# A change to a kernel

A Trainium2 kernel in Tile. Each change is traced through the code before it is run; then its result is given, and at the end why.

## The inputs

From the reference program:

~~~python
D_MODEL = 1024
BATCH = 1
SEQ = 256
DEPTH = 2
GRID_W = 64
CTX_LEN = 256
HEAD_DIM = 64
A_HEADS = 6
A_KV_HEADS = 2
WINDOW = 128
B_HEADS = 4
NA_ROWS = 8
NA_COLS = 16
C_HEADS = 6
C_KV_HEADS = 2
MIX_WIDTH = (A_HEADS + B_HEADS + C_HEADS) * HEAD_DIM
Q_BLOCK = 128
ROPE_BASE = 10000.0
N_EXPERTS = 16
N_EXPERT_GROUPS = 4
TOP_K = 2
D_EXPERT = 512
EXPERT_BLOCK = 512
N_MOD = 6
LN_EPS = 1e-6
QK_EPS = 1e-6
NEG_INF = -1e30
DEEPNORM_ALPHA = (2 * DEPTH) ** 0.25
DEEPNORM_BETA = (8 * DEPTH) ** -0.25
PROJ_SIZES = (A_HEADS * HEAD_DIM, A_KV_HEADS * HEAD_DIM, A_KV_HEADS * HEAD_DIM,
              B_HEADS * HEAD_DIM, B_HEADS * HEAD_DIM, B_HEADS * HEAD_DIM,
              C_HEADS * HEAD_DIM, C_KV_HEADS * HEAD_DIM, C_KV_HEADS * HEAD_DIM)
PROJ_WIDTH = sum(PROJ_SIZES)
VALUE_SLOTS = (2, 5, 8)
kernel_name = 'hybrid_dit_parallel_heads_grouped_moe'
_drawn_inputs = setup_inputs
def setup_inputs(seed: int = 0) -> dict:
    key = jax.random.key(seed)
    ks = jax.random.split(key, 21)
    nrm = jax.random.normal
    f32 = jnp.float32
    col_scale = np.concatenate([np.full((s,), DEEPNORM_BETA if i in VALUE_SLOTS else 1.0, np.float32)
                                for i, s in enumerate(PROJ_SIZES)])
    return {
        'x': nrm(ks[0], (BATCH, SEQ, D_MODEL), f32),
        'c': nrm(ks[1], (BATCH, D_MODEL), f32),
        'ctx': nrm(ks[2], (BATCH, CTX_LEN, D_MODEL), f32),
        'c_ctx': nrm(ks[3], (D_MODEL,), f32),
        'w_in': nrm(ks[4], (DEPTH, D_MODEL, PROJ_WIDTH), f32) * (D_MODEL ** -0.5) * jnp.asarray(col_scale),
        'w_out': nrm(ks[5], (DEPTH, MIX_WIDTH, D_MODEL), f32) * (MIX_WIDTH ** -0.5 * DEEPNORM_BETA),
        'sink': 0.5 * nrm(ks[6], (DEPTH, A_HEADS), f32),
        'rpb': 0.1 * nrm(ks[7], (DEPTH, B_HEADS, 2 * NA_ROWS - 1, 2 * NA_COLS - 1), f32),
        'q_gain': 1.0 + 0.05 * nrm(ks[8], (DEPTH, HEAD_DIM), f32),
        'k_gain': 1.0 + 0.05 * nrm(ks[9], (DEPTH, HEAD_DIM), f32),
        'w_ada': nrm(ks[10], (DEPTH, D_MODEL, N_MOD * D_MODEL), f32) * (0.1 * D_MODEL ** -0.5),
        'b_ada': 0.01 * nrm(ks[11], (DEPTH, N_MOD * D_MODEL), f32),
        'ln1_g': 1.0 + 0.05 * nrm(ks[12], (DEPTH, D_MODEL), f32),
        'ln1_b': 0.01 * nrm(ks[13], (DEPTH, D_MODEL), f32),
        'ln2_g': 1.0 + 0.05 * nrm(ks[14], (DEPTH, D_MODEL), f32),
        'ln2_b': 0.01 * nrm(ks[15], (DEPTH, D_MODEL), f32),
        'w_router': nrm(ks[16], (D_MODEL, N_EXPERTS), f32) * (D_MODEL ** -0.5),
        'router_bias': 0.01 * nrm(ks[17], (N_EXPERTS,), f32),
        'w1': nrm(ks[18], (DEPTH, N_EXPERTS, D_MODEL, D_EXPERT), f32) * (D_MODEL ** -0.5),
        'w3': nrm(ks[19], (DEPTH, N_EXPERTS, D_MODEL, D_EXPERT), f32) * (D_MODEL ** -0.5),
        'w2': nrm(ks[20], (DEPTH, N_EXPERTS, D_EXPERT, D_MODEL), f32) * (D_EXPERT ** -0.5 * DEEPNORM_BETA),
    }
def setup_inputs(seed=0):
    import zlib
    import numpy as np
    out = dict(_drawn_inputs(seed))
    spreads = {}
    factors = {'sink': 38.277, 'rpb': 22.873, 'q_gain': 8.0, 'k_gain': 5.395}
    for name, (base, spread) in spreads.items():
        noise = np.random.default_rng([zlib.crc32(name.encode()), seed]).standard_normal(out[name].shape)
        drawn = base * np.exp(spread * noise) if base else spread * noise
        out[name] = jnp.asarray(drawn.astype(out[name].dtype))
    for name, factor in factors.items():
        out[name] = (out[name] * factor).astype(out[name].dtype)
    return out
~~~

## The kernel

This version passes the check below. Parts that the changes do not touch are left out, as marked.

~~~python
from contextlib import ExitStack
import numpy as np
import concourse.bass as bass
import concourse.tile as tile
from concourse import mybir
from concourse._compat import with_exitstack
F32 = mybir.dt.float32
F32R = mybir.dt.float32r
BF16 = mybir.dt.bfloat16
I32 = mybir.dt.int32
U32 = mybir.dt.uint32
AF = mybir.ActivationFunctionType
ALU = mybir.AluOpType
AX = mybir.AxisListType
PSUM = bass.MemoryType.PSUM
DRAM = bass.MemoryType.DRAM
P = 128
D = 1024
KT = 8
L = 2
NT_LAT = 2
GRID_W = 64
N_TOK = 512
HD = 64
NE = 16
DE = 512
CAP = (112, 64)
ALPHA = float((2 * L) ** 0.25)
EPS = 1e-6
NEG = -1e30
RPB_W = 127
BIG_TOK = 16384.0
RING_A = 3
ADA_EARLY = 2
RING_U = 4
RING_B = 3
DEPTH = 4
PACE = (5, 8)
A_ORDER = (0, 3, 1, 4, 2, 5)
CONSTS = {}
_off = 0
for _n, _w in (("ident", 128), ("bmask", 64), ("sel", 2), ("cosx", 128), ("sinx", 128), ("iota", 128),               ("ig", 4), ("ie", 16), ("aux", 4), ("tri", 128), ("maskA", 256), ("ones", 128)):
    if _n == "tri":
        N_KEEP = _off
    CONSTS[_n] = (_off, _w)
    _off += _w
N_CONST = _off
def const_blob():
    c = np.zeros((P, N_CONST), np.float32)
    def put(name, a):
        o, w = CONSTS[name]
        c[:, o:o + w] = a
# ... lines 53 to 68 left out
    put("ones", 1.0)
    put("aux", i[:, None] + P * np.arange(4)[None, :] - BIG_TOK)
    put("sel", (i[:, None] % 32 == np.arange(2)[None, :]).astype(np.float32))
    put("ig", np.arange(4))
# ... lines 73 to 75 left out
def layers(ctx: ExitStack, tc: tile.TileContext, x_in, x_ctx, c_in, w_in, w_out, w_ada, rows_in, lnv, sink, gains, rpbp,
           w_router, rbias, w1, w3, w2, consts, ln2c, bcol_in, out, dbg=None):
    nc = tc.nc
    V, S, G, T = nc.vector, nc.scalar, nc.gpsimd, nc.tensor
    def dump(name, ap):
        if dbg is not None and name in dbg:
            nc.sync.dma_start(dbg[name], ap)
    cpool = ctx.enter_context(tc.tile_pool(name="const", bufs=1))
    xpool = ctx.enter_context(tc.tile_pool(name="xs", bufs=1))
    ring = ctx.enter_context(tc.tile_pool(name="ring", bufs=RING_A))
    ringu = ctx.enter_context(tc.tile_pool(name="ringu", bufs=RING_U))
    wsp = ctx.enter_context(tc.tile_pool(name="wsp", bufs=3))
    sm = ctx.enter_context(tc.tile_pool(name="sm", bufs=6))
    dpool = ctx.enter_context(tc.tile_pool(name="dram", bufs=1, space=DRAM))
    cst = cpool.tile([P, N_KEEP], F32, name="cst")
    cT = cpool.tile([P, KT, 2], F32, name="cT")
    S.dma_start(cT, c_in)
    xs = xpool.tile([P, 4, D], F32, name="xs")
    nc.sync.dma_start(cst, consts[:, :N_KEEP])
    def cc(name):
        o, w = CONSTS[name]
        return cst[:, o:o + w]
# ... lines 98 to 100 left out
    cbf = cpool.tile([P, P + N_CONST - N_KEEP], BF16, name="cbf")
    G.tensor_copy(cbf[:, :P], ident)
    c2 = ringu.tile([P, 2048], F32, tag="wu", name="c2")[:, :N_CONST - N_KEEP]
    S.dma_start(c2, consts[:, N_KEEP:])
    G.tensor_copy(cbf[:, P:], c2)
    def cb(name):
        o, w = CONSTS[name]
        return cbf[:, P + o - N_KEEP:P + o - N_KEEP + w]
    identb = cbf[:, :P]
    identr = cpool.tile([P, P], F32R, name="identr")
# ... lines 111 to 113 left out
    sinkb = cpool.tile([P, L * 6], F32, name="sinkb")
    G.dma_start(sinkb, sink.partition_broadcast(P))
    nsink = cpool.tile([P, L * 6], F32, name="nsink")
    G.tensor_scalar(out=nsink, in0=sinkb, scalar1=-1.0, scalar2=None, op0=ALU.mult)
    gainb = cpool.tile([P, L, 4, HD], F32, name="gainb")
    G.dma_start(gainb.rearrange("p l f d -> p (l f d)"), gains.partition_broadcast(P))
    rbb = cpool.tile([P, NE], F32, name="rbb")
    G.dma_start(rbb, rbias.partition_broadcast(P))
    wr = cpool.tile([P, KT, NE], F32, name="wr")
    G.dma_start(wr, w_router)
    epsc = cpool.tile([P, 1], F32, name="epsc")
    V.memset(epsc, EPS)
    csil = cpool.tile([P, KT, 32], F32, name="csil")
    V.memset(csil, 0.0)
    S.activation(out=csil[:, :, 0:2], in_=cT, func=AF.Silu)
    lncol = cpool.tile([P, 2, KT], F32, name="lncol")
    G.dma_start(lncol, ln2c)
    zeros = cpool.tile([P, 128], F32, name="zeros")
    V.memset(zeros, 0.0)
    def zero_rows(a):
        n = a.shape[0] * a.shape[1] // (P * 128)
        return S.dma_start(a.rearrange("(p a) (b c) -> p (a b) c", p=P, c=128),
                           zeros[:, None, :].to_broadcast([P, n, 128]))
    def unit(src, pool=ring, tag="w"):
        t = pool.tile([P, 2048], F32, tag=tag, name="w")
        keep["unit"] = nc.sync.dma_start(t, src)
        return t
    def split_w(w, n=1024):
        h = wsp.tile([P, n], F32R, tag="wh", name="wh")
        lo = wsp.tile([P, n], F32R, tag="wl", name="wl")
        S.copy(h, w)
        V.tensor_tensor(out=lo, in0=w, in1=h.bitcast(F32), op=ALU.subtract)
        return h, lo
    def mm3(out_, ah, al, bh, bl, start, stop):
        T.matmul(out_, ah, bh, start=start, stop=False)
        T.matmul(out_, ah, bl, start=False, stop=False)
        T.matmul(out_, al, bh, start=False, stop=stop)
    def rsqrt(v, n):
        yi = sm.tile([P, n], I32, tag="rs_i", bufs=2, name="yi")
        V.tensor_scalar(out=yi, in0=v.bitcast(I32), scalar1=1, scalar2=None, op0=ALU.logical_shift_right)
        y = sm.tile([P, n], F32, tag="rs_y", bufs=2, name="y")
        V.tensor_scalar(out=y.bitcast(I32), in0=yi, scalar1=-1.0, scalar2=float(0x5F3759DF), op0=ALU.mult,
                        op1=ALU.add)
        for _ in range(3):
            a = sm.tile([P, n], F32, tag="rs_a", bufs=2, name="a")
            V.tensor_tensor(out=a, in0=y, in1=y, op=ALU.mult)
            b = sm.tile([P, n], F32, tag="rs_b", bufs=2, name="b")
            V.scalar_tensor_tensor(out=b, in0=a, scalar=-0.5, in1=v, op0=ALU.mult, op1=ALU.mult)
            y2 = sm.tile([P, n], F32, tag="rs_y", bufs=2, name="y2")
# ... lines 163 to 165 left out
    def stats(r):
        st = sm.tile([P, 2, 6], F32, tag="bnst", name="st")
        for j in range(2):
            V.bn_stats(out=st[:, j], in_=r[j])
        mv = sm.tile([P, 2], F32, tag="bnmv", name="mv")
        V.bn_aggr(out=mv, in_=st)
        sd = sm.tile([P, 1], F32, tag="sd", name="sd")
        S.activation(out=sd, in_=mv[:, 1:2], func=AF.Sqrt, bias=epsc)
        ve = sm.tile([P, 1], F32, tag="ve", name="ve")
        V.tensor_scalar(out=ve, in0=mv[:, 1:2], scalar1=EPS, scalar2=None, op0=ALU.add)
        def rstd():
            y = sm.tile([P, 1], F32, tag="ny", name="y")
            V.reciprocal(y, sd)
            a = sm.tile([P, 1], F32, tag="na", name="a")
            V.scalar_tensor_tensor(out=a, in0=y, scalar=y, in1=ve, op0=ALU.mult, op1=ALU.mult)
            V.tensor_scalar(out=a, in0=a, scalar1=-0.5, scalar2=1.5, op0=ALU.mult, op1=ALU.add)
            V.tensor_tensor(out=y, in0=y, in1=a, op=ALU.mult)
            nmr = sm.tile([P, 1], F32, tag="nmr", name="nmr")
            V.scalar_tensor_tensor(out=nmr, in0=mv[:, 0:1], scalar=-1.0, in1=y, op0=ALU.mult, op1=ALU.mult)
            return y, nmr
        return mv[:, 0:1], rstd
    def bcast(pool, src_row, name):
        t = pool.tile([P, D], F32, tag=name, name=name)
        G.dma_start(t.rearrange("p (g c) -> p g c", g=4), src_row)
        return t
    half = [slice(0, 512), slice(512, 1024)]
    toep = dpool.tile([L * 4, GRID_W, 7, GRID_W], F32, name="toep")
    def spread_bias(lh):
        tc.keep_in_program_order(S.dma_start(toep[lh].rearrange("q r k -> r q k"),
                    bass.AP(rpbp.tensor, (lh * 15 + 4) * RPB_W + 63, [[RPB_W, 7], [-1, GRID_W], [1, GRID_W]])))
    modd = [dpool.tile([4, P, 256], F32, name=f"modd{l}") for l in range(L)]
    def mod_row(l, v, r):
        return modd[l][v].rearrange("(g r) c -> r g c", r=32)[r].partition_broadcast(P)
    def ln_row(l, i):
        return lnv[l, i].rearrange("(g c) -> g c", g=4).partition_broadcast(P)
    ucol = [[cpool.tile([P, 2, KT], F32, name=f"ucol{l}{v}") for v in range(2)] for l in range(L)]
    def row_vec(l, v):
        t = adar.tile([P, 256], F32, tag="vec", name="vec")
        tc.keep_in_program_order(
            G.dma_start(t, rows_in[l, v].rearrange("(g c) -> g c", g=4).unsqueeze(1).broadcast_to([4, 32, 256])))
        return t
    def ada(l, v, ps, tag):
        base = row_vec(l, v)
        row = adar.tile([P, 256], F32, tag="row", name="row")
        for u in range(4):
            w = unit(w_ada[l, v, u])
            acc = ps().tile([P, 512], F32, tag=tag, name="ada")
# ... lines 213 to 223 left out
        if v < 2:
            acc = ps().tile([P, 512], F32, tag=tag, name="adat")
# ... lines 226 to 233 left out
        elif v == 4:
            g2 = adar.tile([P, 256], F32, tag="row2", name="g2", bufs=1)
            V.tensor_tensor(out=g2, in0=row, in1=row_vec(l, 6), op=ALU.mult)
            G.dma_start(modd[l][1], g2)
            b2 = adar.tile([P, 256], F32, tag="row2", name="b2", bufs=1)
# ... lines 239 to 243 left out
    ysum = [dpool.tile([n * P, D], F32, name=f"ysum{l}") for l, n in enumerate((4, 2))]
    first_units = []
    keep = {}
    adar = ctx.enter_context(tc.tile_pool(name="adar", bufs=2))
    bcol = adar.tile([P, 256], F32, tag="row2", name="bcol", bufs=1)[:, :2 * KT].rearrange("p (v k) -> p v k", v=2)
    S.dma_start(bcol, bcol_in)
    def ada_first(b, ps, tag, place):
        for v in (1, 0):
            w = place(w_ada[0, v, b])
            acc = ps.tile([P, 512], F32, tag=tag, name="ada")
# ... lines 254 to 258 left out
            row = adar.tile([P, 256], F32, tag="row", name="row")
            V.tensor_copy(row, acc[:, 0:256])
            acc = ps.tile([P, 512], F32, tag=tag, name="adat")
# ... lines 262 to 267 left out
    def ada_steps(ps, tag, todo):
        for a, v in todo:
            yield from ada(a, v, ps, tag)
            if (a, v) == (1, 1):
                fold_norm()
            yield
    def all_of(steps):
        for _ in steps:
            pass
    def fold_norm():
        sc, sh = ucol[1]
        t = sm.tile([P, 2, KT], F32, tag="fold", name="fold")
        V.tensor_tensor(out=t, in0=sc, in1=lncol[:, 1][:, None, :].to_broadcast([P, 2, KT]), op=ALU.mult)
        V.tensor_tensor(out=sh, in0=sh, in1=t, op=ALU.add)
        V.tensor_tensor(out=sc, in0=sc, in1=lncol[:, 0][:, None, :].to_broadcast([P, 2, KT]), op=ALU.mult)
    def pre_moe(l, sb, sr):
# ... lines 284 to 286 left out
        with ExitStack() as st, ExitStack() as su:
            with ExitStack() as sa:
                now = {}
                more_ada = ada_steps(lambda: now["ps"], "s", [(a, v) for a in range(l, L) for v in (range(2, 6) if a == l else range(ADA_EARLY))])
                ap_ = sa.enter_context(tc.tile_pool(name="attn", bufs=1, side="right"))
                qkt = {}
                vt = ap_.tile([P, 4, 512], F32, name="vt")
                wk = sa.enter_context(tc.tile_pool(name="wk", bufs=2, side="right"))
# ... lines 295 to 305 left out
                def evac(out_, in_):
                    nev[0] += 1
                    if nev[0] % 2:
                        S.copy(out_, in_)
                    else:
                        V.tensor_copy(out_, in_)
                class Bank:
                    def __init__(self, key):
                        self.grp, self.b, self.h0, self.h1 = banks[key]
                        self.nb = 1 if self.b < 2 else 2
                        self.nh = self.h1 - self.h0
                        self.o = None
                        self.nm = sm.tile([P, self.nb, self.nh], F32, tag="nm", name="nm", bufs=3)
                        self.z = sm.tile([P, self.nb, self.nh], F32, tag="z", name="z", bufs=3)
                def scores(ps, bk, h):
# ... lines 321 to 325 left out
                    s = ps.tile([P, 512], F32, tag="s", name="s")
# ... lines 327 to 338 left out
                    mx = sm.tile([P, 2], F32, tag="mx", name="mx")
# ... lines 340 to 347 left out
                    p_ = wk.tile([P, 512], F32, tag="p", name="p", bufs=3)
# ... lines 349 to 353 left out
                def values(ps, po, bk, h, p_):
# ... lines 355 to 357 left out
                    if bk.o is None:
                        bk.o = po.tile([P, 512], F32, tag="o", name="o")
                    tp = ps.tile([P, 512], F32, tag="s", name="ptp")
                    for k in range(4):
                        T.transpose(tp[:, k * P:(k + 1) * P], p_[:, k * P:(k + 1) * P], ident)
                    pt = wk.tile([P, 512], F32, tag="pt", name="pt", bufs=3)
# ... lines 364 to 372 left out
                    if bk.grp == "A":
                        es = sm.tile([P, nb, nh], F32, tag="es", name="es", bufs=2)
# ... lines 375 to 378 left out
                    rz = sm.tile([P, nb, nh], F32, tag="rz", name="rz", bufs=2)
# ... lines 380 to 385 left out
                def drain(ps, po, keep_n):
                    while len(pend) > keep_n:
                        values(ps, po, *pend.pop(0))
                def blocks(keys, depth):
                    for key in keys:
                        if key in banks:
                            bk = Bank(key)
                            for h in range(bk.h0, bk.h1):
                                pend.append((bk, h, scores(now["ps"], bk, h)))
                                drain(now["ps"], now["po"], depth)
                                yield
                wq = sa.enter_context(tc.tile_pool(name="wq", bufs=2, side="right"))
                u_hl = [[ringu.tile([P, 2048], F32, tag="wu", name="u").bitcast(F32R).rearrange("p (k c) -> p k c", k=KT)
                         for _ in range(2)] for r in range(2)]
                with ExitStack() as sp:
                    ctab = sp.enter_context(tc.tile_pool(name="ctab", bufs=1, side="right")).tile(
                        [P, 2, 4, HD], F32, name="ctab")
                    wp = sp.enter_context(tc.tile_pool(name="wp", bufs=2, side="right"))
                    pp = sp.enter_context(tc.tile_pool(name="pp", bufs=4, space=PSUM))
                    ps = sp.enter_context(tc.tile_pool(name="ps", bufs=3, space=PSUM))
                    po = sp.enter_context(tc.tile_pool(name="po", bufs=1, space=PSUM))
                    if l == 0:
                        early = [ap_.tile([P, 5120], F32, tag=tag, name="early") for tag in ("qkAB", "qkC")]
                        early = [t[:, u * 2048:u * 2048 + 2048] for t in early for u in range(2)]
                        def place(src):
                            if not early:
                                return unit(src)
                            t = early.pop(0)
                            nc.sync.dma_start(t, src)
                            return t
# ... lines 416 to 420 left out
                    def modulate(k2):
                        for r in range(2):
# ... lines 423 to 425 left out
                            tp = ps.tile([P, 512], F32, tag="s", name="xtp")
# ... lines 427 to 431 left out
                            uf = wp.tile([P, 512], F32, tag="wa", name="uf")
# ... lines 433 to 446 left out
                    def rope(src, t, h0, h1, ca, sn):
                        n = h1 - h0
                        sh = src[:, h0 * HD:h1 * HD]
                        t1 = wp.tile([P, 512], F32, tag="wa", name="t1")
                        t2 = wp.tile([P, 512], F32, tag="wb", name="t2")
# ... lines 452 to 460 left out
                    def finish(grp, t, src, lo, rs=None):
# ... lines 462 to 464 left out
                        if grp not in qkt:
                            qkt[grp] = ap_.tile([P, 10, N_TOK], F32R, tag="qkC" if grp == "C" else "qkAB",
# ... lines 467 to 485 left out
                        hl = wq.tile([P, 1280], F32R, tag="hl", name="hl")
# ... lines 487 to 500 left out
                        while a < n:
                            m = min(4, n - a)
                            tp = now["ps"].tile([P, 512], F32R, tag="s", name="qtp")
# ... lines 504 to 509 left out
                    def project(grp):
                        lo = lows[grp]
                        acc = [pp.tile([P, 512], F32, tag="pp", name=f"pj{t}") for t in range(4)]
# ... lines 513 to 531 left out
                        for t in range(4):
                            c = wq.tile([P, 512], F32, tag="wc", name="pc", bufs=4)
# ... lines 534 to 536 left out
                        if grp == "C":
                            ss = sm.tile([P, 4, 8], F32, tag="ss", name="ss", bufs=1)
                            if last:
                                V.memset(ss, 1.0)
                            for t in range(4):
                                sq = wp.tile([P, 512], F32, tag="wb", name="sq")
# ... lines 543 to 552 left out
                    def tidy():
                        if todo:
                            finish(*todo.pop(0))
# ... lines 556 to 583 left out
                with ExitStack() as sp:
                    wk2 = sp.enter_context(tc.tile_pool(name="wk2", bufs=1, side="right"))
                    ps = sp.enter_context(tc.tile_pool(name="ps_b", bufs=6, space=PSUM))
                    po = sp.enter_context(tc.tile_pool(name="po_b", bufs=2, space=PSUM))
                    o_hl = [ringu.tile([P, 2048], F32, tag="wu", name="o").bitcast(F32R).rearrange(
                        "p (x k c) -> p x k c", x=2, k=KT) for _ in range(n_out)]
                    bt = wk2.tile([P, 2, 4, 256], F32, name="bias")
# ... lines 591 to 612 left out
                    for t in range(n_out):
                        for a in range(0, KT, 4):
                            tp = ps.tile([P, 512], F32, tag="s", name="otp")
# ... lines 616 to 624 left out
                    if l > 0:
                        lg, lb = [wk2.tile([P, D], F32, name=f"lnb{i}") for i in range(2)]
# ... lines 627 to 631 left out
            rt = sr.enter_context(tc.tile_pool(name="rt", bufs=1, side="right"))
            bcp = st.enter_context(tc.tile_pool(name="bc", bufs=1, side="right"))
            tmp = st.enter_context(tc.tile_pool(name="tmp", bufs=2, side="right"))
            wos = su.enter_context(tc.tile_pool(name="wos", bufs=1))
            u2d = dpool.tile([n_out * P, D], F32, name=f"u2d{l}")
            aff = sm.tile([P, n_out, NE], F32, tag="aff", bufs=1, name="aff")
            mods = {}
            def load_mods(r):
                mods[r] = [bcast(bcp, mod_row(l, v, r), f"mod{v}") for v in range(3)]
# ... lines 641 to 644 left out
            pp = st.enter_context(tc.tile_pool(name="po", bufs=4, space=PSUM))
            pt2 = st.enter_context(tc.tile_pool(name="po2", bufs=2, space=PSUM))
            lgt = st.enter_context(tc.tile_pool(name="po3", bufs=1, space=PSUM)).tile([P, 512], F32, name="lgt")
            whl = []
            def w_half(kt):
                if kt % 2 == 0:
                    whl.append(unit(w_out[l, kt // 2]))
                w = whl[kt // 2][:, kt % 2 * 1024:kt % 2 * 1024 + 1024]
                if kt < 3:
                    return split_w(w)
                h = wos.tile([P, 1024], F32R, name=f"h{kt}")
                lo = wos.tile([P, 1024], F32R, name=f"l{kt}")
                S.copy(h, w)
                V.tensor_tensor(out=lo, in0=w, in1=h.bitcast(F32), op=ALU.subtract)
                return h, lo
            def product(t, n, kt, acc):
                wh, wl = ws[kt]
                mm3(acc, o_hl[t][:, 0, kt], o_hl[t][:, 1, kt], wh[:, half[n]], wl[:, half[n]],
                    start=(kt == 0), stop=(kt == 7))
            def residual(t, n, z, acc):
                V.tensor_tensor(out=z[:, half[n]], in0=acc, in1=mods[t // 2][0][:, half[n]], op=ALU.mult)
                V.scalar_tensor_tensor(out=z[:, half[n]], in0=xs[:, t, half[n]], scalar=ALPHA, in1=z[:, half[n]],
                                       op0=ALU.mult, op1=ALU.add)
            def post_norm(t, z):
                _, gg, bb = mods[t // 2]
                mean, rstd = stats([z[:, h] for h in half])
                u2 = tmp.tile([P, D], F32, tag="u2", name="u2")
# ... lines 672 to 674 left out
                for n in range(2):
# ... lines 676 to 678 left out
                    V.scalar_tensor_tensor(out=u2[:, half[n]], in0=u2[:, half[n]], scalar=y, in1=bb[:, half[n]],
                                           op0=ALU.mult, op1=ALU.add)
                keep["u2 written"] = nc.sync.dma_start(u2d[t * P:(t + 1) * P], u2)
                S.activation(out=xs[:, t], in_=z, func=AF.Identity, scale=y, bias=nmr)
                G.tensor_tensor(out=xs[:, t], in0=xs[:, t], in1=lg, op=ALU.mult)
                G.tensor_tensor(out=xs[:, t], in0=xs[:, t], in1=lb, op=ALU.add)
                return u2
            def router(t, u2):
                for hf in range(2):
                    tp = pt2.tile([P, 512], F32, tag="tp", name="u2p")
# ... lines 689 to 691 left out
                    ut = tmp.tile([P, 512], F32, tag="u2t", name="ut")
                    S.copy(ut, tp)
                    for k in range(4):
                        kt = hf * 4 + k
                        T.matmul(lgt[:, t * NE:(t + 1) * NE], ut[:, k * P:(k + 1) * P], wr[:, kt], start=(kt == 0),
                                 stop=(kt == 7))
                S.activation(out=aff[:, t], in_=lgt[:, t * NE:(t + 1) * NE], func=AF.Sigmoid)
            ws, before = [], None
            for t in range(n_out):
                acc = [pp.tile([P, 512], F32, tag="acc", name="oacc") for n in range(2)]
                z = tmp.tile([P, D], F32, tag="z", name="z")
# ... lines 703 to 716 left out
                if t == n_out - 1:
                    su.close()
                    ringb = sb.enter_context(tc.tile_pool(name="ringb", bufs=RING_B))
                before = (t, post_norm(t, z))
            router(*before)
            dump(f"x1_{l}", xs)
            dump(f"aff{l}", aff)
        return ringb, rt, u2d, aff
    def route(l, aff, nt, mp, ps):
        cap = CAP[l]
        sh = [P, nt, NE]
        tt = lambda nm, shape=sh, dt=F32: mp.tile(shape, dt, name=nm)
        sel = tt("sel")
        gs, g2 = tt("gs", [P, nt, 8]), tt("g2", [P, nt, 4])
        G.memset(gs, 4 * NEG)
        V.tensor_tensor(out=sel, in0=aff, in1=rbb[:, None, :].to_broadcast(sh), op=ALU.add)
        s4 = sel.rearrange("p t (g e) -> p (t g) e", e=4)
        hi, lo = tt("hi", [P, nt * 4, 2]), tt("lo", [P, nt * 4, 2])
        V.tensor_tensor(out=hi, in0=s4[:, :, 0::2], in1=s4[:, :, 1::2], op=ALU.max)
        V.tensor_tensor(out=lo, in0=s4[:, :, 0::2], in1=s4[:, :, 1::2], op=ALU.min)
        g2f = g2.rearrange("p t g -> p (t g)")
        h1 = tt("h1", [P, nt * 4])
        V.tensor_tensor(out=h1, in0=hi[:, :, 0], in1=hi[:, :, 1], op=ALU.min)
        V.tensor_tensor(out=g2f, in0=lo[:, :, 0], in1=lo[:, :, 1], op=ALU.max)
        V.tensor_tensor(out=hi[:, :, 0], in0=hi[:, :, 0], in1=hi[:, :, 1], op=ALU.max)
        V.tensor_tensor(out=g2f, in0=g2f, in1=h1, op=ALU.max)
        V.tensor_tensor(out=gs[:, :, 0:4], in0=hi[:, :, 0].rearrange("p (t g) -> p t g", g=4), in1=g2, op=ALU.add)
        def top(src, key):
            m8, i8 = tt(f"m8{key}", [P, nt, 8]), tt(f"i8{key}", [P, nt, 8], U32)
            for t in range(nt):
                V.max(out=m8[:, t], in_=src[:, t])
            for t in range(nt):
                V.max_index(out=i8[:, t], in_max=m8[:, t], in_values=src[:, t])
            f8 = tt(f"f8{key}", [P, nt, 2])
            V.tensor_copy(f8, i8[:, :, 0:2])
            return f8
        gi = top(gs, "g")
        off = tt("off", [P, nt, 4])
        V.tensor_tensor(out=off, in0=cc("ig")[:, None, :].to_broadcast([P, nt, 4]),
                        in1=gi[:, :, 0:1].to_broadcast([P, nt, 4]), op=ALU.not_equal)
        V.scalar_tensor_tensor(out=s4, in0=off.rearrange("p t g -> p (t g)").unsqueeze(2).to_broadcast([P, nt * 4, 4]),
                               scalar=NEG, in1=s4, op0=ALU.mult, op1=ALU.add)
        ei = top(sel, "e")
        ohs = []
        for k in range(2):
            oh = tt(f"oh{k}")
            V.tensor_tensor(out=oh, in0=cc("ie")[:, None, :].to_broadcast(sh), in1=ei[:, :, k:k + 1].to_broadcast(sh),
                            op=ALU.is_equal)
            ohs.append(oh)
        aux = tt("auxg", [P, nt, NE, 2])
        G.tensor_copy(aux[:, :, :, 0], cc("aux")[:, :nt].unsqueeze(2).to_broadcast(sh))
        ohb = tt("ohb", sh, BF16)
        V.tensor_tensor(out=ohb, in0=ohs[0], in1=ohs[1], op=ALU.add)
        pp = ps.tile([P, 512], F32, tag="ix", name="posp")
        for t in range(nt):
            for t0 in range(t + 1):
                T.matmul(pp[:, t * NE:(t + 1) * NE], trib if t0 == t else onesb, ohb[:, t0], start=(t0 == 0),
                         stop=(t0 == t))
        for t in range(nt):
            T.matmul(pp[:, 128:128 + NE], onesb, ohb[:, t], start=(t == 0), stop=(t == nt - 1))
        chosen, gsum = tt("chosen"), tt("gsum", [P, nt])
        V.tensor_tensor(out=chosen, in0=aff, in1=ohb, op=ALU.mult)
        V.reduce_sum(out=gsum, in_=chosen, axis=AX.X)
        V.reciprocal(gsum, gsum)
        V.tensor_tensor(out=aux[:, :, :, 1], in0=chosen, in1=gsum.unsqueeze(2).to_broadcast(sh), op=ALU.mult)
        posm = tt("posm")
        V.tensor_scalar(out=posm, in0=ohb, scalar1=-1.0, scalar2=4096.0, op0=ALU.add, op1=ALU.mult)
        V.tensor_tensor(out=posm, in0=posm, in1=pp[:, 0:nt * NE].rearrange("p (t e) -> p t e", e=NE), op=ALU.add)
        dump(f"posm{l}", posm)
        def rest():
            V.reduce_max(out=cmaxf, in_=pp[:, 128:128 + NE], axis=AX.X)
            V.tensor_copy(cmax, cmaxf)
        cmaxf, cmax = tt("cmaxf", [P, 1]), tt("cmax", [P, 1], I32)
        return posm, aux, rest, cmax
    class Experts:
        def __init__(self, l, nt, u2d, m1, m2, ps1, ps2):
            self.m1 = m1
            self.l, self.nt, self.cap, self.u2d = l, nt, CAP[l], u2d
            self.m2, self.ps1, self.ps2 = m2, ps1, ps2
        def tokens(self, pm, ax):
            nt, cap, m1 = self.nt, self.cap, self.m1
            oh = m1.tile([P, nt, cap], F32, tag="oh", name="oh")
            V.tensor_tensor(out=oh, in0=cc("iota")[:, None, :cap].to_broadcast([P, nt, cap]),
                              in1=pm.unsqueeze(2).to_broadcast([P, nt, cap]), op=ALU.is_equal)
            ix = self.ps1.tile([P, 512], F32, tag="ix", name="ix")
            for t in range(nt):
                T.matmul(ix[:cap, 0:2], oh[:, t], ax[:, t], start=(t == 0), stop=(t == nt - 1))
            ii = sm.tile([P, 1], I32, tag="ixi", name="ii")
            keep["index"] = V.tensor_scalar(out=ii[:cap], in0=ix[:cap, 0:1], scalar1=BIG_TOK, scalar2=None, op0=ALU.add)
            gs = sm.tile([P, 1], F32, tag="gs", name="gs")
            V.tensor_copy(gs[:cap], ix[:cap, 1:2])
            xg = m1.tile([P, D], F32, tag="xg", name="xg")
            G.memset(xg[:cap], 0.0)
            keep["gather"] = G.indirect_dma_start(xg[:cap], None, self.u2d, bass.IndirectOffsetOnAxis(ap=ii[:cap], axis=0),
                                 bounds_check=nt * P - 1, oob_is_err=False)
            return xg, gs, ii, oh
        def transposed(self, src, n, tag):
            kk, cap, pool = n // P, self.cap, self.m1 if tag == "x" else self.m2
            h = pool.tile([P, kk, P], F32R, tag=tag + "h", name="h")
            lo = pool.tile([P, kk, P], F32R, tag=tag + "l", name="lo")
            for a in range(0, kk, 4):
                tp = self.ps2.tile([P, 512], F32, tag="tp", name="tp")
                for k in range(4):
                    T.transpose(tp[:, k * P:k * P + cap], src[:cap, (a + k) * P:(a + k + 1) * P], ident[:cap, :cap])
                tv = tp.rearrange("p (k c) -> p k c", k=4)[:, :, :cap]
                S.copy(h[:, a:a + 4, :cap], tv)
                V.tensor_tensor(out=lo[:, a:a + 4, :cap], in0=tv, in1=h[:, a:a + 4, :cap].bitcast(F32),
                                op=ALU.subtract)
            return h, lo
        def up(self, m, x, piece):
            cap = self.cap
            xh, xl = x
            a = self.ps1.tile([P, 512], F32, tag=f"h{m}", name="hacc")
            for u in range(2):
                for q in range(2):
                    wh, wl = split_w(piece(2 * u + q))
                    for k in range(2):
                        kt = u * 4 + q * 2 + k
                        mm3(a[:cap], xh[:, kt, :cap], xl[:, kt, :cap], wh[:, k * 512:(k + 1) * 512],
                            wl[:, k * 512:(k + 1) * 512], start=(kt == 0), stop=(kt == 7))
            if m == 1:
                return a
            hs = self.m2.tile([P, DE], F32, tag="hs", name="hs")
            S.activation(out=hs[:cap], in_=a[:cap], func=AF.Silu)
            return hs
        def gated(self, hs, a):
            V.tensor_tensor(out=hs[:self.cap], in0=hs[:self.cap], in1=a[:self.cap], op=ALU.mult)
            return hs
        def result(self, hs, piece):
            cap = self.cap
            hh, hlo = self.transposed(hs, DE, "g")
            acc = [self.ps1.tile([P, 512], F32, tag=f"y{n}", name="yacc") for n in range(2)]
            for k in range(4):
                wh, wl = split_w(piece(k))
                for n in range(2):
                    mm3(acc[n][:cap], hh[:, k, :cap], hlo[:, k, :cap], wh[:, half[n]], wl[:, half[n]],
                        start=(k == 0), stop=(k == 3))
            return acc
        def add(self, acc, gs, ii, dst):
            cap = self.cap
            y = self.m2.tile([P, D], F32, tag="y", name="y")
            for n in range(2):
                S.mul(y[:cap, half[n]], acc[n][:cap], gs[:cap])
            G.indirect_dma_start(dst, bass.IndirectOffsetOnAxis(ap=ii[:cap], axis=0), y[:cap], None,
                                 bounds_check=self.nt * P - 1, oob_is_err=False, compute_op=ALU.add)
    def moe(l, ringb, rt, u2d, aff, nt, sb, ahead):
        cap = CAP[l]
        with ExitStack() as st:
            mp = st.enter_context(tc.tile_pool(name="moe", bufs=1, side="right"))
            m1 = st.enter_context(tc.tile_pool(name="moe1", bufs=2))
            m2 = st.enter_context(tc.tile_pool(name="moe2", bufs=2))
            ps1 = st.enter_context(tc.tile_pool(name="ps1", bufs=1, space=PSUM))
            ps2 = st.enter_context(tc.tile_pool(name="ps2", bufs=2, space=PSUM))
            posm, aux, rest, cmax = route(l, aff, nt, rt, ps1)
            ex = Experts(l, nt, u2d, m1, m2, ps1, ps2)
            nun, recent = [0], []
            def eunit(src):
                i = nun[0]
                nun[0] += 1
                j = i % (RING_A + RING_U + RING_B)
                pool = (ring, "w") if j < RING_A else (ringu, "wu") if j < RING_A + RING_U else (ringb, "wb")
                t = pool[0].tile([P, 2048], F32, tag=pool[1], name="w")
                d = nc.sync.dma_start(t, src)
                recent.append(d)
                if i >= 10:
                    order(d, recent[i - DEPTH], mybir.DependencyClass.Sync)
                if PACE[0] <= i < PACE[1]:
                    order(d, keep["u2 written"], mybir.DependencyClass.NoSync)
                elif PACE[1] <= i < 10:
                    order(d, keep["index"], mybir.DependencyClass.Sync)
                return t
            def order(a, b, kind):
                tc.add_manual_dep(a.ins, b.ins.name, mybir.DependencyInfo(kind, mybir.DependencyReason.DATA),
                                  reason="order")
            def load(w, e):
                us = [eunit(w[l, e, u]) for u in range(2)]
                return lambda i: us[i // 2][:, i % 2 * 1024:i % 2 * 1024 + 1024]
            toks = [ex.tokens(posm[:, :, e], aux[:, :, e]) for e in range(2)]
            rest()
            x = ex.transposed(toks[0][0], D, "x")
            hs = ex.up(0, x, load(w1, 0))
            for e in range(NE):
                xn = ex.transposed(toks[e + 1][0], D, "x") if e + 1 < NE else None
                hs = ex.gated(hs, ex.up(1, x, load(w3, e)))
                if e + 2 < NE:
                    toks.append(ex.tokens(posm[:, :, e + 2], aux[:, :, e + 2]))
                if e == 2:
                    rows_ = [mod_row(l, 3, r) for r in range(nt // 2)]
                    if l == L - 1:
                        rows_ += [ln_row(l, 2), ln_row(l, 3)]
                    bcs = [mp.tile([P, D], F32, name=f"bcm{i}") for i in range(len(rows_))]
                    for tl, r in zip(bcs, rows_):
                        order(G.dma_start(tl.rearrange("p (g c) -> p g c", g=4), r), keep["gather"],
                              mybir.DependencyClass.NoSync)
                if e == NE - 1:
                    break
                hn = ex.up(0, xn, load(w1, e + 1))
                ex.add(ex.result(hs, load(w2, e)), *toks[e][1:3], ysum[l])
                x, hs = xn, hn
            oht = m2.tile([P, nt, P], F32R, tag="oht", name="oht", bufs=1)
            tp = ps2.tile([P, 512], F32, tag="tp", name="tp")
# ... lines 918 to 920 left out
            yu = [ringb.tile([P, 2048], F32, tag="wb", name="yu") for _ in range(nt // 2)]
            ys = [yu[t // 2][:, t % 2 * D:t % 2 * D + D] for t in range(nt)]
            piece = load(w2, NE - 1)
            for u in range(nt // 2):
                keep["sums"] = nc.sync.dma_start(yu[u].rearrange("p (t c) -> p t c", t=2), ysum[l].rearrange("(u t p) c -> u p t c", t=2, p=P)[u])
            acc = ex.result(hs, piece)
            ahead(order)
            for t in range(nt):
                eng = V if t < nt // 2 else G
                eng.tensor_tensor(out=ys[t], in0=ys[t], in1=bcs[t // 2], op=ALU.mult)
                eng.tensor_tensor(out=xs[:, t], in0=xs[:, t], in1=ys[t], op=ALU.add)
            yl, yl2 = [], [ringb.tile([P, 2048], F32, tag="wb", name="yl") for _ in range(2)]
            yt = m2.tile([P, D], F32, tag="y", name="yt")
            for r in range(nt // 2):
                yl.append([y2[:, r * D:r * D + D].bitcast(F32R) for y2 in yl2])
                for n in range(2):
                    hh, lo = [y[:cap, half[n]] for y in yl[r]]
                    V.scalar_tensor_tensor(out=yt[:cap, half[n]], in0=acc[n][:cap], scalar=toks[-1][1][:cap],
                                           in1=bcs[r][:cap, half[n]], op0=ALU.mult, op1=ALU.mult)
                    S.copy(hh, yt[:cap, half[n]])
                    V.tensor_tensor(out=lo, in0=yt[:cap, half[n]], in1=hh.bitcast(F32), op=ALU.subtract)
            over = nc.values_load(cmax[0:1, 0:1], min_val=0, max_val=nt * P)
            with tc.If(over > cap):
                yov = dpool.tile([nt * P, D], F32, name=f"yov{l}")
                zero_rows(yov)
                with tc.For_i(0, NE, 1) as e:
                    def load_e(w):
                        def piece(i):
                            t = m2.tile([P, 1024], F32, tag="wo", name="wo", bufs=1)
                            src = w[l, bass.ds(e, 1), i // 2].rearrange("o p c -> (o p) c")
                            nc.sync.dma_start(t, src[:, i % 2 * 1024:i % 2 * 1024 + 1024])
                            return t
                        return piece
                    pc = m2.tile([P, nt], F32, tag="pc", name="pc", bufs=1)
                    V.tensor_copy(pc, posm[:, :, bass.ds(e, 1)].rearrange("p t o -> p (t o)"))
                    axe = m2.tile([P, nt, 2], F32, tag="axe", name="axe", bufs=1)
                    V.tensor_copy(axe, aux[:, :, bass.ds(e, 1)].rearrange("p t o c -> p t (o c)"))
                    for r in range(-(-nt * P // cap) - 1):
                        V.tensor_scalar(out=pc, in0=pc, scalar1=-float(cap), scalar2=None, op0=ALU.add)
                        xg, gs, ii, _ = ex.tokens(pc, axe)
                        x = ex.transposed(xg, D, "x")
                        hs = ex.gated(ex.up(0, x, load_e(w1)), ex.up(1, x, load_e(w3)))
                        ex.add(ex.result(hs, load_e(w2)), gs, ii, yov)
                for t in range(nt):
                    yo = m2.tile([P, D], F32, tag="wo", name="yo", bufs=1)
                    nc.sync.dma_start(yo, yov[t * P:(t + 1) * P])
                    V.tensor_tensor(out=yo, in0=yo, in1=bcs[t // 2], op=ALU.mult)
                    V.tensor_tensor(out=xs[:, t], in0=xs[:, t], in1=yo, op=ALU.add)
            for t in range(nt):
                pool, tags = ((ps1, ("h0", "h1")), (ps2, ("tp", "tp")), (ps1, ("y0", "y1")))[t % 3]
                acc = [pool.tile([P, 512], F32, tag=tag, name="racc") for tag in tags]
                for n in range(2):
                    T.matmul(acc[n], ident, xs[:, t, half[n]], start=True, stop=False)
                    for i in range(2):
                        T.matmul(acc[n], oht[:cap, t], yl[t // 2][i][:cap, half[n]], start=False, stop=i == 1)
                mean, rstd = stats(acc)
                if l < L - 1:
                    y, nmr = rstd()
                    for n in range(2):
                        S.activation(out=xs[:, t, half[n]], in_=acc[n], func=AF.Identity, scale=y, bias=nmr)
                else:
                    z = ys[t]
                    for n in range(2):
                        V.scalar_tensor_tensor(out=z[:, half[n]], in0=acc[n], scalar=mean, in1=bcs[-2][:, half[n]],
                                               op0=ALU.subtract, op1=ALU.mult)
                    y, _ = rstd()
                    for n in range(2):
                        V.scalar_tensor_tensor(out=z[:, half[n]], in0=z[:, half[n]], scalar=y, in1=bcs[-1][:, half[n]],
                                               op0=ALU.mult, op1=ALU.add)
                        (nc.sync if n else nc.scalar).dma_start(out[t * P:(t + 1) * P, half[n]], z[:, half[n]])
            dump(f"x2_{l}", xs)
    for l in range(L):
        with ExitStack() as sb, ExitStack() as sr:
            ringb, rt, u2d, aff = pre_moe(l, sb, sr)
            def ahead(order):
                if l == 0:
                    for u in range(RING_A):
                        first_units.append(unit(w_in[1, u]))
                        order(keep["unit"], keep["sums"], mybir.DependencyClass.NoSync)
            moe(l, ringb, rt, u2d, aff, 2 if l == L - 1 else 4, sb, ahead)
def arrange(inp):
    f = lambda n: np.asarray(inp[n])
# ... lines 1003 to 1040 left out
    out["rpb"] = rp
    out["w_router"] = cont(f("w_router").reshape(KT, P, NE).transpose(1, 0, 2))
    out["router_bias"] = f("router_bias")
    up = lambda a: cont(a.reshape(L, NE, 2, 4, P, DE).swapaxes(3, 4)).reshape(L, NE, 2, P, 2048)
    out["w1"], out["w3"] = up(f("w1")), up(f("w3"))
    out["w2"] = pairs_of_rows(f("w2"), 2)
    out["consts"] = const_blob()
    out["ln2c"] = cont(np.stack([f("ln2_g")[0], f("ln2_b")[0]]).reshape(2, KT, P).transpose(2, 0, 1))
    return out
ORDER = ["x", "ctx", "c", "w_in", "w_out", "w_ada", "rows", "lnv", "sink", "gains", "rpb", "w_router", "router_bias",
         "w1", "w3", "w2", "consts", "ln2c", "bcol"]
def kernel(**inputs):
    import concourse.bacc as bacc
    from concourse.bass_utils import run_bass_kernel_spmd
    nc = bacc.Bacc("TRN2", target_bir_lowering=False, num_devices=1)
    arr = arrange(inputs)
    feeds, args = {}, []
    for name in ORDER:
        a = np.ascontiguousarray(arr[name])
        feeds[f"in_{name}_dram"] = a
        args.append(nc.dram_tensor(f"in_{name}_dram", a.shape, mybir.dt.from_np(a.dtype), kind="ExternalInput").ap())
    args.append(nc.dram_tensor("out_0_dram", (256, D), F32, kind="ExternalOutput").ap())
    with tile.TileContext(nc, schedule_with_timeline_sim=True) as tc:
        layers(tc, *args)
    r = run_bass_kernel_spmd(nc, [feeds], core_ids=[0])
    return r.results[0]["out_0_dram"].reshape(1, 256, D)
~~~

## The check

Each version is built for the chip and then run in the instruction-level simulator with its race detector on. The run must end, and the outputs must be finite and agree with the reference within bounds. A version can fail by a data race, a semaphore race, a deadlock, NaN or inf, wrong values, a read of memory that it has not written, or a refusal by the build. The simulator fills memory that was never written with NaN and refuses most reads of bytes that still belong to an earlier tile. Tile gives a tile its slot at its first write; tiles of one tag take their slots in the order in which the code first writes them, while other ready work may be reordered; a deadlock over slots is found when the kernel is built. The race detector takes semaphore waits and drains, with what follows from them, as order. Queue order serves between TensorE's matmuls and transposes, except in the row-tile case below; on another engine it does not order a compute instruction's write after an earlier compute instruction's read, whatever the distance. It also counts as data races, when nothing orders them, two engines on one PSUM bank and 32-partition quadrant, reads included; two matmuls from different row tiles of one tiling mode into one bank and quadrant; and two Pool instructions in which different Q7 cores both read or both write the same 16 partitions, the cores being counted from each operand's start partition. A wait on an engine's compute instruction covers its earlier compute instructions. Most reads of SBUF or PSUM bytes last written under another tensor's name are refused, padding included.

## Change 1, to the kernel above

~~~diff
--- before.py
+++ after.py
@@ -35,7 +35,7 @@
 RING_U = 4
 RING_B = 3
 DEPTH = 4
-PACE = (5, 8)
+PACE = 8
 A_ORDER = (0, 3, 1, 4, 2, 5)
 CONSTS = {}
 _off = 0
@@ -783,11 +783,11 @@
         V.tensor_scalar(out=posm, in0=ohb, scalar1=-1.0, scalar2=4096.0, op0=ALU.add, op1=ALU.mult)
         V.tensor_tensor(out=posm, in0=posm, in1=pp[:, 0:nt * NE].rearrange("p (t e) -> p t e", e=NE), op=ALU.add)
         dump(f"posm{l}", posm)
-        def rest():
-            V.reduce_max(out=cmaxf, in_=pp[:, 128:128 + NE], axis=AX.X)
-            V.tensor_copy(cmax, cmaxf)
-        cmaxf, cmax = tt("cmaxf", [P, 1]), tt("cmax", [P, 1], I32)
-        return posm, aux, rest, cmax
+        most, most_i = tt("most", [P, 1]), tt("most_i", [P, 1], I32)
+        counts = pp[:, 128:128 + NE]
+        V.reduce_max(out=most, in_=counts, axis=AX.X)
+        V.tensor_copy(most_i, most)
+        return posm, aux, counts, most_i
     class Experts:
         def __init__(self, l, nt, u2d, m1, m2, ps1, ps2):
             self.m1 = m1
@@ -802,7 +802,7 @@
             for t in range(nt):
                 T.matmul(ix[:cap, 0:2], oh[:, t], ax[:, t], start=(t == 0), stop=(t == nt - 1))
             ii = sm.tile([P, 1], I32, tag="ixi", name="ii")
-            keep["index"] = V.tensor_scalar(out=ii[:cap], in0=ix[:cap, 0:1], scalar1=BIG_TOK, scalar2=None, op0=ALU.add)
+            V.tensor_scalar(out=ii[:cap], in0=ix[:cap, 0:1], scalar1=BIG_TOK, scalar2=None, op0=ALU.add)
             gs = sm.tile([P, 1], F32, tag="gs", name="gs")
             V.tensor_copy(gs[:cap], ix[:cap, 1:2])
             xg = m1.tile([P, D], F32, tag="xg", name="xg")
@@ -867,7 +867,7 @@
             m2 = st.enter_context(tc.tile_pool(name="moe2", bufs=2))
             ps1 = st.enter_context(tc.tile_pool(name="ps1", bufs=1, space=PSUM))
             ps2 = st.enter_context(tc.tile_pool(name="ps2", bufs=2, space=PSUM))
-            posm, aux, rest, cmax = route(l, aff, nt, rt, ps1)
+            posm, aux, counts, most = route(l, aff, nt, rt, ps1)
             ex = Experts(l, nt, u2d, m1, m2, ps1, ps2)
             nun, recent = [0], []
             def eunit(src):
@@ -880,19 +880,46 @@
                 recent.append(d)
                 if i >= 10:
                     order(d, recent[i - DEPTH], mybir.DependencyClass.Sync)
-                if PACE[0] <= i < PACE[1]:
+                if PACE <= i < 10:
                     order(d, keep["u2 written"], mybir.DependencyClass.NoSync)
-                elif PACE[1] <= i < 10:
-                    order(d, keep["index"], mybir.DependencyClass.Sync)
                 return t
             def order(a, b, kind):
                 tc.add_manual_dep(a.ins, b.ins.name, mybir.DependencyInfo(kind, mybir.DependencyReason.DATA),
                                   reason="order")
             def load(w, e):
-                us = [eunit(w[l, e, u]) for u in range(2)]
+                us = early.pop(0) if early else [eunit(w[l, e, u]) for u in range(2)]
                 return lambda i: us[i // 2][:, i % 2 * 1024:i % 2 * 1024 + 1024]
+            early = [[eunit(w[l, e, u]) for u in range(2)] for w, e in ((w1, 0), (w3, 0), (w1, 1), (w2, 0), (w3, 1))]
+            with tc.If(nc.values_load(most[0:1, 0:1], min_val=0, max_val=nt * P) > cap):
+                cnt, rnd = m2.tile([P, NE], F32, name="cnt", bufs=1), m2.tile([P, NE], F32, name="rnd", bufs=1)
+                rounds = m2.tile([P, NE], I32, name="rounds", bufs=1)
+                V.tensor_copy(cnt, counts)
+                V.memset(rnd, 0.0)
+                n_max = -(-nt * P // cap) - 1
+                for r in range(n_max):
+                    V.scalar_tensor_tensor(out=rnd, in0=cnt, scalar=float((r + 1) * cap), in1=rnd, op0=ALU.is_gt,
+                                           op1=ALU.add)
+                V.tensor_copy(rounds, rnd)
+                with tc.For_i(0, NE, 1) as e:
+                    def load_e(w):
+                        def piece(i):
+                            t = m2.tile([P, 1024], F32, tag="wo", name="wo", bufs=1)
+                            src = w[l, bass.ds(e, 1), i // 2].rearrange("o p c -> (o p) c")
+                            nc.sync.dma_start(t, src[:, i % 2 * 1024:i % 2 * 1024 + 1024])
+                            return t
+                        return piece
+                    pc = m2.tile([P, nt], F32, tag="pc", name="pc", bufs=1)
+                    V.tensor_copy(pc, posm[:, :, bass.ds(e, 1)].rearrange("p t o -> p (t o)"))
+                    axe = m2.tile([P, nt, 2], F32, tag="axe", name="axe", bufs=1)
+                    V.tensor_copy(axe, aux[:, :, bass.ds(e, 1)].rearrange("p t o c -> p t (o c)"))
+                    n = nc.values_load(rounds[0:1, bass.ds(e, 1)], min_val=0, max_val=n_max)
+                    with tc.For_i(0, n, 1):
+                        V.tensor_scalar(out=pc, in0=pc, scalar1=-float(cap), scalar2=None, op0=ALU.add)
+                        xg, gs, ii, _ = ex.tokens(pc, axe)
+                        x = ex.transposed(xg, D, "x")
+                        hs = ex.gated(ex.up(0, x, load_e(w1)), ex.up(1, x, load_e(w3)))
+                        ex.add(ex.result(hs, load_e(w2)), gs, ii, ysum[l])
             toks = [ex.tokens(posm[:, :, e], aux[:, :, e]) for e in range(2)]
-            rest()
             x = ex.transposed(toks[0][0], D, "x")
             hs = ex.up(0, x, load(w1, 0))
             for e in range(NE):
@@ -939,33 +966,6 @@
                                            in1=bcs[r][:cap, half[n]], op0=ALU.mult, op1=ALU.mult)
                     S.copy(hh, yt[:cap, half[n]])
                     V.tensor_tensor(out=lo, in0=yt[:cap, half[n]], in1=hh.bitcast(F32), op=ALU.subtract)
-            over = nc.values_load(cmax[0:1, 0:1], min_val=0, max_val=nt * P)
-            with tc.If(over > cap):
-                yov = dpool.tile([nt * P, D], F32, name=f"yov{l}")
-                zero_rows(yov)
-                with tc.For_i(0, NE, 1) as e:
-                    def load_e(w):
-                        def piece(i):
-                            t = m2.tile([P, 1024], F32, tag="wo", name="wo", bufs=1)
-                            src = w[l, bass.ds(e, 1), i // 2].rearrange("o p c -> (o p) c")
-                            nc.sync.dma_start(t, src[:, i % 2 * 1024:i % 2 * 1024 + 1024])
-                            return t
-                        return piece
-                    pc = m2.tile([P, nt], F32, tag="pc", name="pc", bufs=1)
-                    V.tensor_copy(pc, posm[:, :, bass.ds(e, 1)].rearrange("p t o -> p (t o)"))
-                    axe = m2.tile([P, nt, 2], F32, tag="axe", name="axe", bufs=1)
-                    V.tensor_copy(axe, aux[:, :, bass.ds(e, 1)].rearrange("p t o c -> p t (o c)"))
-                    for r in range(-(-nt * P // cap) - 1):
-                        V.tensor_scalar(out=pc, in0=pc, scalar1=-float(cap), scalar2=None, op0=ALU.add)
-                        xg, gs, ii, _ = ex.tokens(pc, axe)
-                        x = ex.transposed(xg, D, "x")
-                        hs = ex.gated(ex.up(0, x, load_e(w1)), ex.up(1, x, load_e(w3)))
-                        ex.add(ex.result(hs, load_e(w2)), gs, ii, yov)
-                for t in range(nt):
-                    yo = m2.tile([P, D], F32, tag="wo", name="yo", bufs=1)
-                    nc.sync.dma_start(yo, yov[t * P:(t + 1) * P])
-                    V.tensor_tensor(out=yo, in0=yo, in1=bcs[t // 2], op=ALU.mult)
-                    V.tensor_tensor(out=xs[:, t], in0=xs[:, t], in1=yo, op=ALU.add)
             for t in range(nt):
                 pool, tags = ((ps1, ("h0", "h1")), (ps2, ("tp", "tp")), (ps1, ("y0", "y1")))[t % 3]
                 acc = [pool.tile([P, 512], F32, tag=tag, name="racc") for tag in tags]
~~~

### Trace

1. The hunks, in order.
 - `PACE` goes from a pair to 8.
 - `route` drops `rest()`. It creates `most` and `most_i` in `rt`, reads `pp[:, 128:144]` at once and returns that PSUM slice as `counts`.
 - `tokens` no longer stores `keep["index"]`.
 - `moe` unpacks four values.
 - `eunit` paces only i = 8 and 9.
 - `load` pops from `early`, a list of ten units in tags `w`, `wu` and `wb`.
 - The overflow `tc.If` moves before `toks`. It adds `cnt`, `rnd` and `rounds` in `m2`, a nested `For_i(0, n, 1)`, and adds into `ysum[l]`.
 - The old overflow block, with `yov`, is removed.

2. Does any reader of a dropped name remain? `PACE[0]`, `PACE[1]` and `keep["index"]` were read only in `eunit`, which no longer uses them. `rest` and `cmax` have no printed reader left. `zero_rows` stays defined. The four-value return matches the call.

3. Do the early units reach the right products? The list order is w1/0, w3/0, w1/1, w2/0, w3/1. The consumers call `load(w1, 0)`, then for e=0 `load(w3, 0)`, `load(w1, 1)` and `load(w2, 0)`, then for e=1 `load(w3, 1)`. These are the same five. The sixth call is `load(w1, 2)`, which finds `early` empty and loads i = 10, 11. While the list itself is built, `eunit` is called directly, so the name `early` inside `load` is not needed yet.

4. Do ten units fit in the slots? Units 0..2 take three `w`, 3..6 four `wu` and 7..9 three `wb`. That is 3+4+3 = 10, one slot each. None of the ten needs a slot from another of the ten. Unit 10 has j = 0 and follows unit 0, whose readers are in `ex.up(0, x, load(w1, 0))`, traced earlier. A middle unit, 23, has j = 3 and follows unit 13; j = 3 again gives `wu`. The last unit of the layer is 16·3·2 − 1 = 95. The rotation is the old one.

5. What do units 0..9 wait for? The `w` slots follow the `w_out` units, and in layer 0 the `wu` slots follow `o_hl`, last read by `product`. `ringb` opens after `su.close()`. None of these ends needs routing. Units 8 and 9 get a NoSync edge after `keep["u2 written"]`, itself an `nc.sync` DMA of an earlier phase. No cycle forms.

6. Unit 10 has a Sync edge on `recent[6]`, issued before the `If` while unit 10 comes after it. The edge points backward in program order, as do the data edges of the early tiles, which also cross the block. Units 11, 12 and 13 do the same with 7, 8 and 9. The direction gives no cycle.

7. Are `most` and `most_i` legal and written? `V.reduce_max` reads one PSUM input, filled by `T.matmul(pp[:, 128:128 + NE], onesb, ...)`, and writes SBUF on VectorE. The int32 copy feeds `values_load(most[0:1, 0:1])`. Because `onesb` sums over all partitions, row 0 holds the whole counts.

8. PSUM tag `ix` has one slot, since `ps1` has `bufs=1`. Can the `If` deadlock? `pp` holds the slot. Its readers are `posm`, `reduce_max` and, inside the `If`, `V.tensor_copy(cnt, counts)`. The next `ix` tile first written is in `ex.tokens(pc, axe)`, inside the nested loops. The copy of `counts` precedes both loops and depends on nothing from `tokens`. If the release can follow the copy inside the block, the slot is free before `T.matmul(ix...)`. If it could happen only after the `If`, the inner tile would wait for a slot that the enclosing block keeps. The block is scheduled as one unit, but the printed lines do not say where such a release goes. In data order there is no cycle. This stays the main risk of the change.

9. Do other inner tiles compete with tiles held across the block? `oh`, `xg`, `xh`, `xl`, `hs`, `gh`, `gl`, `y`, `wo`, `h0`, `h1`, `y0`, `y1` and `tp` have no earlier live user, because `toks` is now made after the block. `wsp` tiles of `w_out` end with `product`. The early units are in other tags.

10. Is the round count right? With cap 112 and nt = 4, `n_max` = ceil(512/112) − 1 = 4, with thresholds 112, 224, 336 and 448. A count of 113 gives 1, a count of 225 gives 2 and 512 gives 4. With cap 64 and nt = 2, `n_max` = 3 and 256 gives 3. Round one subtracts cap from `pc` before `tokens`, so it serves positions cap..2cap−1. The main path serves 0..cap−1, so no token is counted twice. Unchosen tokens hold about −4096, which never equals iota.

11. Are `rnd` and `rounds` written before they are read? `V.memset(rnd, 0.0)` covers the tile, the `scalar_tensor_tensor` works in place on equal patterns, and `rounds` is copied before the loop that reads it. All are SBUF operands starting at partition 0. `cnt` is a VectorE copy with one PSUM input. Three tiles of 64 bytes add little space.

12. Does the sum into `ysum[l]` change the result? The old code computed xs += ysum·bcs and then xs += yov·bcs. Now ysum + overflow is multiplied by the same `bcs[t // 2]`. Index 16384 for an empty row is beyond `nt * P - 1` and is dropped. The Trainium skill's page on DMA says that an accumulate beside another access of the same bytes needs the earlier one's semaphore wait. All adds name the same DRAM tile, so Tile orders them, as it does the sixteen regular ones. The zeroing of `ysum` is in lines left out, and nothing printed moves it.

13. In-flight early DMAs meet the loops' semaphore resets. The back edge is a drain and an all-engine barrier. In layer 0 the previous code also had `unit(w_in[1, u])` loads in flight over an `If` with a loop.

14. What left with the removed block? `yov`, its zeroing and its reads of `bcs` went together, and no other reader waited on them. The final `T.matmul(acc[n], ident, xs...)` still depends on the `xs` adds. `keep["gather"]` may be set inside the `If`, but `toks` overwrites it before its use at e == 2, where it names the gather of expert 4.

15. Weighing. No wrong index, unwritten byte or unordered access appears. The riskiest new access is `V.tensor_copy(cnt, counts)` inside the `If`, with the single `ix` slot wanted later in the same block. The copy standing before both loops closes it in data order, while the release position stays open. A slot deadlock at build is the alternative. The forecast is a pass, with modest confidence.

Verdict before the run: it passes the check (chance of passing: 57 in 100).

### Result

The version deadlocked.

~~~text
DeadlockException: Deadlock detected!
Tile ix_3396 (needed by I-3351, BassTileLoopBlock from kernel.py::903) is waiting for a slot of tag 'ix' (without tag= or offset=, a tile's tag is its name) of pool 'ps1' (bufs=1); all of that tag's slots are held by posp_3278.
If the tiles on a line above must be live at the same time, raise bufs= for their tag or give some of them another tag.
  line 1063, in kernel: with tile.TileContext(nc, schedule_with_timeline_sim=True) as tc:
~~~

## Trying a fix

Step 8's second alternative happened: `posp_3278` is `pp`, held by the `counts` read inside the `If`; `ix_3396` is the tile of `tokens` that the loop block at line 903 needs. The counts must reach SBUF before the `If`, without giving `ix` another PSUM bank.

~~~diff
--- before.py
+++ after.py
@@ -785,5 +785,6 @@
         dump(f"posm{l}", posm)
         most, most_i = tt("most", [P, 1]), tt("most_i", [P, 1], I32)
-        counts = pp[:, 128:128 + NE]
+        counts = tt("counts", [P, NE])
+        V.tensor_copy(counts, pp[:, 128:128 + NE])
         V.reduce_max(out=most, in_=counts, axis=AX.X)
         V.tensor_copy(most_i, most)
@@ -892,11 +893,10 @@
             early = [[eunit(w[l, e, u]) for u in range(2)] for w, e in ((w1, 0), (w3, 0), (w1, 1), (w2, 0), (w3, 1))]
             with tc.If(nc.values_load(most[0:1, 0:1], min_val=0, max_val=nt * P) > cap):
-                cnt, rnd = m2.tile([P, NE], F32, name="cnt", bufs=1), m2.tile([P, NE], F32, name="rnd", bufs=1)
+                rnd = m2.tile([P, NE], F32, name="rnd", bufs=1)
                 rounds = m2.tile([P, NE], I32, name="rounds", bufs=1)
-                V.tensor_copy(cnt, counts)
                 V.memset(rnd, 0.0)
                 n_max = -(-nt * P // cap) - 1
                 for r in range(n_max):
-                    V.scalar_tensor_tensor(out=rnd, in0=cnt, scalar=float((r + 1) * cap), in1=rnd, op0=ALU.is_gt,
+                    V.scalar_tensor_tensor(out=rnd, in0=counts, scalar=float((r + 1) * cap), in1=rnd, op0=ALU.is_gt,
                                            op1=ALU.add)
                 V.tensor_copy(rounds, rnd)
~~~

The last reads of `pp` now stand in `route`, before the `If`, so its release needs nothing from the block and `ix` is free for the loop. `counts` takes 64 bytes in `rt` where `cnt` took 64 in `m2`, leaving the total equal. The deadlock may have hidden a fault in the nested loop with a register count, or in the Sync edges from units 10 to 13 across the block. A pass is more likely than not. Chance of passing: 70 in 100.

The patched version passed the check.

The run confirms that the build gets past the slot wait and that the check passes; it was not run on a chip. The patch cures the fault: the last read of `pp` comes before the block. It gives up only the direct read of PSUM by `reduce_max`, which now follows one more copy. Every part of the change stays. Whether the inputs enter the overflow branch is not shown, so its rounds are not proven.

## Why change 1 failed

Tile releases a tile only after every accessor, and schedules an `If` with all that is inside it as one discrete unit; both rules are Tile's. That the release falls after the enclosing block is inferred, and the passing run agrees with it. Before the change, `rest()` made the last read of `pp` outside the `If`, so the loop found the only slot of `ix` free.

On a chip. The build stops while the instructions are being ordered, so no program exists and nothing reaches a chip.

The trace in hindsight. Step 8 found the exact place: slot, holder, reader and requester. It added "In data order there is no cycle" and kept the release position open as the main risk, although the two rules above point to the second alternative.

The comparison with the passing kernel was not made. There the overflow loop also called `ex.tokens`, but nothing inside its block touched `pp`. Step 15 took the data order as closing the question, although it admitted that "the release position stays open", and forecast a pass from it.

Step 12 miscounts the regular adds into `ysum[l]`. The expert loop breaks at `e == NE - 1` before `ex.add`, so there are fifteen in a layer, and the last expert's result goes through `yl` instead. The slip has no bearing on the deadlock. The ten early units of step 4 and the round counts of step 10 hold on recount.

To carry over. When a change moves an access to a tile made before a `tc.If` into that block, check whether a new tile in the block, in a loop or not, needs a slot of the same tag. If it does and the older tile holds the only slot, every access to the older tile should come before the block, whatever the order of lines inside it; another slot or another tag is the alternative.
